# A change to a kernel

A Trainium2 kernel in raw Bass. Each change is traced through the code before it is run; then its result is given, and at the end why.

## The inputs

From the reference program:

~~~python
D_MODEL = 1024
BATCH = 1
SEQ = 2048
DEPTH = 1
DEC_BATCH = 8
DEC_SEQ = 1
PAST_LEN = 4096
PAGE_SIZE = 128
GLA_HEADS = 4
GLA_DV = D_MODEL // 2 // GLA_HEADS
GLA_DK = GLA_DV // 2
GLA_WIDTH = GLA_HEADS * GLA_DV
GLA_KWIDTH = GLA_HEADS * GLA_DK
GLA_RANK = 16
GLA_TAU = 16.0
GLA_CHUNK = 64
SWA_HEADS = 8
SWA_HD = 64
SWA_KV_HEADS = 2
SWA_GROUP = SWA_HEADS // SWA_KV_HEADS
SWA_WIDTH = SWA_HEADS * SWA_HD
SWA_KVWIDTH = SWA_KV_HEADS * SWA_HD
WINDOW = 128
MIX_WIDTH = GLA_WIDTH + SWA_WIDTH
EPS = 1e-6
NEG_INF = -1e30
SPLITS = (GLA_KWIDTH, GLA_KWIDTH, GLA_WIDTH, GLA_WIDTH, GLA_RANK,
          SWA_WIDTH, SWA_KVWIDTH, SWA_KVWIDTH, SWA_WIDTH)
IN_WIDTH = sum(SPLITS)
SPLIT_POINTS = [int(o) for o in np.cumsum(SPLITS)[:-1]]
kernel_name = "hymba_gla_swa_sink_step"
_drawn_inputs = setup_inputs
def setup_inputs(seed: int = 0) -> dict:
    key = jax.random.key(seed)
    ks = jax.random.split(key, 16)
    w_buf = min(WINDOW, PAST_LEN)
    f32 = jnp.float32
    return {
        "x_prompt": jax.random.normal(ks[0], (BATCH, SEQ, D_MODEL), f32),
        "x_sample": jax.random.normal(ks[1], (DEC_BATCH, DEC_SEQ, D_MODEL), f32),
        "state_gla": 0.5 * jax.random.normal(ks[2], (DEPTH, DEC_BATCH, GLA_HEADS, GLA_DK, GLA_DV), f32),
        "cache_win_k": jax.random.normal(ks[3], (DEPTH, DEC_BATCH, w_buf, SWA_KV_HEADS, SWA_HD), f32),
        "cache_win_v": jax.random.normal(ks[4], (DEPTH, DEC_BATCH, w_buf, SWA_KV_HEADS, SWA_HD), f32),
        "norm_in": 1.0 + 0.01 * jax.random.normal(ks[5], (DEPTH, D_MODEL), f32),
        "w_in": jax.random.normal(ks[6], (DEPTH, D_MODEL, IN_WIDTH), f32) * D_MODEL ** -0.5,
        "w_gate_up": jax.random.normal(ks[7], (DEPTH, GLA_RANK, GLA_KWIDTH), f32) * GLA_RANK ** -0.5,
        "b_gate": 0.1 * jax.random.normal(ks[8], (DEPTH, GLA_KWIDTH), f32),
        "gla_norm": 1.0 + 0.01 * jax.random.normal(ks[9], (DEPTH, GLA_DV), f32),
        "attn_sinks": 0.5 * jax.random.normal(ks[10], (DEPTH, SWA_HEADS), f32),
        "w_out": jax.random.normal(ks[11], (DEPTH, MIX_WIDTH, D_MODEL), f32) * MIX_WIDTH ** -0.5,
        "norm_f": 1.0 + 0.01 * jax.random.normal(ks[12], (D_MODEL,), f32),
    }
def setup_inputs(seed=0):
    import zlib
    import numpy as np
    out = dict(_drawn_inputs(seed))
    spreads = {}
    factors = {'norm_in': 3.645, 'gla_norm': 40.334, 'attn_sinks': 64.0, 'norm_f': 33.31}
    for name, (base, spread) in spreads.items():
        noise = np.random.default_rng([zlib.crc32(name.encode()), seed]).standard_normal(out[name].shape)
        drawn = base * np.exp(spread * noise) if base else spread * noise
        out[name] = __import__('jax').numpy.asarray(drawn.astype(out[name].dtype))
    for name, factor in factors.items():
        out[name] = (out[name] * factor).astype(out[name].dtype)
    return out
~~~

## The kernel

This version passes the check below. Parts that the changes do not touch are left out, as marked.

~~~python
from contextlib import ExitStack
import concourse.bass as bass
from concourse import mybir
F32 = mybir.dt.float32
F16 = mybir.dt.float16
BF16 = mybir.dt.bfloat16
I32 = mybir.dt.int32
ALU = mybir.AluOpType
ACT = mybir.ActivationFunctionType
AX = mybir.AxisListType
P = 128
D = 1024
# ... lines 13 to 19 left out
FT = HG * DK // P
KVH, GRP, HD = 2, 4, 64
# ... lines 22 to 42 left out
class Tile:
    def __init__(self, off, j=None):
        self.off, self.j = off, j
# ... lines 46 to 52 left out
    def static(self):
        return self.j is None
    @property
    def tokens(self):
        return NS if self.static and self.off == NT else P
    @property
    def sample(self):
        return self.static and self.off == NT
class Events:
    def __init__(self, sem, names):
        self.sem, self.names = sem, names
    def at(self, name, t):
        return t.n * len(self.names) + (self.names.index(name) + 1)
    def wait(self, eng, name, t):
        if not (t.static and t.off < 0):
            eng.wait_ge(self.sem, self.at(name, t))
class Ring:
    def __init__(self, banks, full, freed, order, tail=None, head=None):
        self.banks, self.full, self.freed, self.order = banks, full, freed, order
        self.tail = order if tail is None else tail
        self.head = [(u, n) for n in range(2) for u, _ in order] if head is None else head
# ... lines 74 to 77 left out
    def _in_head(self, t):
        return t.static and t.off < 2
    def bank(self, name, t):
        if self._in_head(t):
            return self.banks[self.head.index((name, t.off)) % 2]
        return self.banks[(len(self.order) * t.p + self._index(name, t)) % 2]
    def wait_full(self, eng, name, t):
        if self._in_head(t):
            eng.wait_ge(self.full, self.head.index((name, t.off)) + 1)
        else:
            eng.wait_ge(self.full, t.n * len(self.order) + (self._index(name, t) + 1))
    def wait_freed(self, eng, name, t):
        who = dict(self._list(t))[name]
        if self._in_head(t):
            before = self.head[:self.head.index((name, t.off)) + 1]
            eng.wait_ge(self.freed[who], sum(1 for u, _ in before if dict(self.order)[u] == who))
            return
        total = sum(1 for _, w in self.order if w == who)
        rank = [u for u, w in self._list(t) if w == who].index(name) + 1
        eng.wait_ge(self.freed[who], t.n * total + rank)
    def wait_free(self, eng, name, t):
        if self._in_head(t):
            i = self.head.index((name, t.off))
            if i >= 2:
                before, n = self.head[i - 2]
# ... lines 103 to 109 left out
def bcast(ap, axis, n):
    ap = ap.unsqueeze(axis)
    shape = list(ap.shape)
    shape[axis] = n
    return ap.broadcast_to(shape)
def hymba_step_kernel(nc, xT_d, xq_d, xsT_d, xs_d, w_d, gin_d, gout_d, wgu_d, bg_d, sink_d, normf_d, normfT_d,
                      state_d, kcT_d, vc_d, sinks_s_d, ident_d, tri_d, lvl_d, leafscan_d, band_d,
                      y_d, ys_d, Sp_d, kp_d, vp_d, Ss_d, ksT_d, vs_d):
    with ExitStack() as ctx:
        def sb(name, shape, dt=F32):
            return ctx.enter_context(nc.sbuf_tensor(name, shape, dt))
        def sem(name):
            return ctx.enter_context(nc.semaphore(name))
# ... lines 123 to 141 left out
        flex = sb("flex", [P, 8192])
        stage = [flex[:, 4096 * s:4096 * s + 4096] for s in range(2)]
        stage += [w[:, :, :].rearrange("p d c -> p (d c)").bitcast(F32) for w in (wo_hi, wo_lo)]
        at = [0]
        def part(n):
            at[0] += n
            return flex[:, at[0] - n:at[0]]
        xres = part(D)
        QE = part(4 * FT * P).rearrange("p (l f h c) -> p l f h c", l=4, f=FT, h=2)
        gates = part(D)
        PT = part(2 * 2 * P).rearrange("p (h k c) -> p h k c", h=2, k=2)
        KST = part(HG * DK)
        at[0] = 4096
        EX = part(8 * FT * P).rearrange("p (s f c) -> p s f c", s=8, f=FT)
        PR = part(2 * 2 * 2 * P).rearrange("p (s h c) -> p s h c", s=2, h=2)
        QL = part(FT * P).rearrange("p (f c) -> p f c", f=FT)
        AT = part(HG * P).rearrange("p (h c) -> p h c", h=HG)
        bsum = part(FT * P).rearrange("p (f c) -> p f c", f=FT)
        assert at[0] <= 8192
        lsum = sb("decay_sum_leaf", [P, FT, P])
        ogT_hi = sb("ogT_hi", [P, DT, P], F16)
        ogT_lo = sb("ogT_lo", [P, DT, P], F16)
# ... lines 164 to 170 stand in the diff
        leafscan = sb("leaf_scan", [P, 2, P])
        diag = sb("rstd_diag", [P, P])
        gin = sb("norm_in", [P, DT])
        gout = sb("gla_norm", [P, DT])
        wgu = sb("w_gate_up", [RANK, HG * DK])
        bg = sb("b_gate", [P, FT])
        sink = sb("sinks", [P, 8])
        nsink = sb("neg_sinks", [P, 8])
        wabs = sb("w_abs", [P, 2, DT])
        wcol = sb("w_col", [P, 4])
        gs = sb("w_scale", [P, 2, DT])
        inv = sb("inv_scale", [P, NG])
        invq = sb("inv_scale_q", [P, 2])
        ones = sb("ones", [P, 1])
        xst = sb("x_stat", [P, 2, 8])
        ost = sb("o_stat", [P, 8, HG])
        hst = sb("h_stat", [P, 8])
        wst = sb("win_stat", [P, 6, 8])
        amax = sb("row_max", [P, 4])
        isc = sb("row_unscale", [P, 2])
# ... lines 191 to 199 left out
        tail_out = sem("tail_out")
        w_row = sem("w_rowmax_done")
        w_max = sem("w_max_done")
        w_scaled = sem("w_scale_done")
        w_dve = sem("w_dve_steps")
        w_hi_done = sem("w_hi_done")
        w_lo_done = sem("w_lo_done")
        w_lo_pool = sem("w_lo_pool")
        w_in_place = sem("w_scaled_in_place")
        w_hi_pool = sem("w_hi_for_pool")
        first_in = sem("first_in")
        ones_set = sem("ones_set")
        init = sem("init_done")
        pj = Ring(banks[0:2], sem("proj_full"), {"act": sem("proj_freed_act"), "dve": sem("proj_freed_dve")},
                  [("bc", "dve"), ("gqk", "act"), ("sq", "act"), ("sklow", "dve"), ("gv", "dve"),
                   ("gg", "act"), ("sg", "act")],
                  [("bc", "dve"), ("gqk", "act"), ("sq", "act"), ("sklow", "dve"), ("gv", "dve"), ("low", "act"),
                   ("gates", "act"), ("z", "dve"), ("kt", "dve"), ("kv0", "dve"), ("kv1", "dve"), ("sc0", "dve"),
                   ("sc1", "dve"), ("kv2", "dve"), ("kv3", "dve"), ("pT", "dve"), ("pv", "dve"), ("o", "dve"),
                   ("ss", "dve"), ("y", "dve"), ("hs", "dve")],
# ... lines 220 to 226 stand in the diff
                  [("glT", "act"), ("z", "dve"), ("pt0", "dve"), ("pt1", "act"), ("pt2", "act"), ("pt3", "act"),
                   ("KST", "act"), ("SU", "dve"), ("og0", "dve"), ("og1", "dve")])
        act_u = Events(sem("act_norm"), ["ssq", "ln", "exp", "hi"])
        dve_u = Events(sem("dve_norm"), ["ms", "n0", "n1", "rstd", "diag", "lo"])
        act_g = Events(sem("act_gla"), ["az", "ez", "l1", "E"])
        dve_g = Events(sem("dve_gla"), ["mz", "la", "lc", "scan", "Q", "QF", "L16"])
# ... lines 233 to 240 stand in the diff
                                        "gsc1", "isc", "hms", "hn0", "hn1", "hr", "y"])
        act_o = Events(sem("act_out"), ["oss", "oln", "oexp", "hi0", "hi1", "hss", "hln", "hexp"])
        kT_in = sem("sample_keys_in")
        v_in = sem("sample_values_in")
        state_in = sem("sample_state_in")
        sx_in = sem("sample_x_in")
        smp = {"act": Events(sem("sample_act"), ["az", "ez", "l1", "a", "exp", "oln", "oexp", "hln", "hexp"]),
               "dve": Events(sem("sample_dve"), [
                   "mz", "km", "qz", "q2", "la", "kT", "qsz", "qs", "mx0", "mx", "nm", "esi", "sum", "den", "rden",
                   "pn", "sq", "n0", "n1", "rstd", "on", "gg", "am", "amc", "rsc", "rscs", "og", "hi", "lo",
                   "isc", "h0", "h1", "hsq", "hsum", "hn0", "hn1", "hr", "hn", "out"]),
               "pool": Events(sem("sample_pool"), ["am"])}
        w_at = [0]
        def wpart(n):
            w_at[0] += n
            return w_region[:, w_at[0] - n:w_at[0]]
        s_state = wpart(NS * FT * DV).rearrange("p (b f c) -> p b f c", b=NS, f=FT)
        s_kT = wpart(NS * P).rearrange("p (b c) -> p b c", b=NS)
        s_v = wpart(NS * P).rearrange("p (b c) -> p b c", b=NS)
        s_km = wpart(NS * HG * DK).rearrange("p (b c) -> p b c", b=NS)[0:NS]
# ... lines 261 to 284 left out
        def head(u, i):
            return (u // 2 * 2 + i) * KVH + u % 2
# ... lines 287 to 306 left out
        def _(sp):
            def load_x(t):
                n = t.tokens
                if not (t.static and t.off < 1):
# ... lines 311 to 316 left out
                if not (t.static and t.off < 1):
# ... lines 318 to 335 left out
            for dst, src in ((gout[:, :], gout_d), (wgu[:, :], wgu_d), (bg[:, :], bg_d), (sink[:, :], sink_d), (normf[:, :], normf_d),
                             (leafmask[:, :], tri_d), (lvlmask[:, :, :], lvl_d), (leafscan[:, :, :], leafscan_d),
                             (band[:, :, :], band_d), (s_sink[:, 0:1], sinks_s_d),
# ... lines 339 to 345 left out
            def body(t):
                n = t.tokens
                if not (t.static and t.off == 0):
                    sp.wait_ge(y_out, t.n * 16)
                sp.dma_start(xres, xq_d[bass.ds(t.n, 1)].rearrange("a p c -> (a p) c")).then_inc(xres_in, 16)
                if not (t.static and t.off + 2 > NT):
# ... lines 352 to 386 left out
        def _(pe):
# ... lines 388 to 413 left out
            def proj(t, name):
                if t.static and t.off <= 1:
# ... lines 416 to 419 left out
                dve_u.wait(pe, "lo", t)
                bank = pj.bank(name, t)
                if name == "gqk":
                    mm = features(t, bank, 0, COL[name], 4)
                elif name == "sq":
                    mm = features(t, bank, 0, COL[name], 4)
                elif name == "gates":
                    mm = features(t, bank, 0, COL["gg"], DT, step=NS)
                elif name == "sklow":
                    features(t, bank, 0, COL[name], 1)
                    mm = rows(t, bank, P, COL[name] + P, P + RANK)
                else:
                    mm = rows(t, bank, 0, COL[name], 512)
                mm.then_inc(pj.full, 1)
            def scores(t, pair):
                units = [f"s{2 * pair + h}" for h in range(KVH)]
                for name in units:
                    at_ring.wait_free(pe, name, t)
                if pair == 0:
                    pj.wait_freed(pe, "sq", t)
# ... lines 440 to 461 stand in the diff
                        c = (2 * i + kb) * P
                        tp = nc.tensor.transpose(bank[:, c:c + P], PR[:, u % 2, i, kb * P:kb * P + P], ident[:, :])
                tp.then_inc(tr.full, 1)
            def values(t, u):
                if u == 0 and not (t.static and t.off == 0):
                    dve_o.wait(pe, "sg", t + -1)
                tr.wait_freed(pe, f"pt{u}", t)
                h = u % 2
                for i in range(2):
                    c = (u // 2 * 2 + i) * P + h * HD
                    for kb in range(2):
                        mm = nc.tensor.matmul(accS[:, c:c + HD], PT[:, i, kb, :],
                                              vwin[:, t.p, kb, h * HD:h * HD + HD], start=kb == 0, stop=kb == 1)
                mm.then_inc(pe_pv.sem, 1)
            def turn_low(t):
                tr.wait_free(pe, "glT", t)
                pj.wait_freed(pe, "sklow", t)
                nc.tensor.transpose(tr.bank("glT", t)[0:RANK, 0:P], glow[:, t.p, :], ident[:, :]).then_inc(tr.full, 1)
            def gate_up(t):
                tr.wait_free(pe, "z", t)
# ... lines 482 to 487 left out
            def leaf_scores(t):
                for h in range(2):
                    at_ring.wait_free(pe, f"leaf{h}", t)
                dve_g.wait(pe, "QF", t)
                for f in range(FT):
                    for h in range(2):
                        r = h * DK
                        mm = nc.tensor.matmul(at_ring.bank(f"leaf{h}", t)[:, f * P:f * P + P],
                                              EX[r:r + DK, S_LEAFK, f, :], QL[r:r + DK, f, :], start=True, stop=True)
                        if f == FT - 1:
                            mm.then_inc(at_ring.full, 1)
            def level_scores(t, name, l0):
                at_ring.wait_free(pe, name, t)
                bank = at_ring.bank(name, t)
                for l in range(2):
                    for f in range(FT):
                        c = (l * FT + f) * P
                        mm = nc.tensor.matmul(bank[:, c:c + P], EX[:, l0 + l, f, :],
                                              QE[:, l0 + l, f].rearrange("p h c -> p (h c)"), start=True, stop=True)
                mm.then_inc(at_ring.full, 1)
            def turn_keys(t):
                tr.wait_free(pe, "KST", t)
                dve_g.wait(pe, "QF", t)
                for f in range(FT):
                    tp = nc.tensor.transpose(tr.bank("KST", t)[:, f * P:f * P + P], EX[:, S_STATE, f, :], ident[:, :])
                tp.then_inc(tr.full, 1)
            def gla_out(t):
                if not (t.static and t.off == 0):
                    dve_o.wait(pe, "gg", t + -1)
                    tr.wait_freed(pe, "SU", t + -1)
                at_ring.wait_freed(pe, "L2", t)
                pj.wait_freed(pe, "gv", t)
                for f in range(FT):
                    nc.tensor.matmul(accG[:, f * 2 * DV:(f + 1) * 2 * DV], EX[:, S_INTER, f, :],
                                     S_bd[:, f].rearrange("p h c -> p (h c)"), start=f == 0, stop=False,
                                     skip_group_check=True)
                for h in range(HG):
                    mm = nc.tensor.matmul(accG[:, h * DV:h * DV + DV], AT[:, h, :],
                                          gv[:, t.p, h * DV:h * DV + DV], start=False, stop=h == HG - 1,
                                          skip_group_check=True)
# ... lines 528 to 537 left out
            def turn_out(t, g):
# ... lines 539 to 543 left out
                for k in range(4):
                    c = (4 * g + k) * P
                    tp = nc.tensor.transpose(bank[:, k * P:k * P + n], gates[0:n, c:c + P], ident[0:n, 0:n])
                tp.then_inc(tr.full, 1)
            def out_proj(t, g):
                n = t.tokens
                name = f"y{g}"
                at_ring.wait_free(pe, name, t)
                if g == 0:
                    tr.wait_freed(pe, "og1", t)
                    if t.static and t.off == 0:
# ... lines 555 to 557 left out
                split_product(at_ring.bank(name, t)[0:n, :],
                              [(ogT_hi[:, f, 0:n], ogT_lo[:, f, 0:n], wo_hi[:, f, c:c + 512], wo_lo[:, f, c:c + 512])
                               for f in range(DT)]).then_inc(at_ring.full, 1)
# ... lines 561 to 564 left out
            def s_turn_low():
                bank = s_begin("low")
                pj.wait_freed(pe, "sklow", S)
                nc.tensor.transpose(bank[0:RANK, 0:NS], glow[0:NS, S.p, :], ident[0:NS, 0:NS]).then_inc(pj.full, 1)
# ... lines 569 to 575 left out
            def s_turn_keys():
                bank = s_begin("kt")
                for f in range(FT):
                    tp = nc.tensor.transpose(bank[0:NS, f * P:f * P + P], gk[:, S.p, f, 0:NS], ident[:, :])
# ... lines 580 to 596 left out
            def s_turn_probs():
                bank = s_begin("pT")
                after(pe, "dve_pn")
                for b in range(NS):
                    tp = nc.tensor.transpose(bank[:, 8 * b:8 * b + 8], s_p[:, b, :], ident[0:8, 0:8])
# ... lines 602 to 634 left out
            for name, n in pj.head[:-4]:
# ... lines 636 to 639 left out
            pe.wait_ge(init, 1)
            def body(t):
                nxt = t + 1
                early = t.static and t.off == 0
                turn_low(t)
                if early:
# ... lines 646 to 652 left out
                if early:
# ... lines 654 to 660 left out
                if not early:
# ... lines 662 to 671 left out
                if not early:
# ... lines 673 to 679 left out
                if not (t.static and t.off + 2 > NT):
# ... lines 681 to 728 left out
        def _(act):
# ... lines 730 to 733 left out
            def norm_rows(t):
# ... lines 735 to 738 left out
                nc.scalar.activation(s[:, 3:4], s[:, 2:3], ACT.Exp, scale=-0.5).then_inc(act_u.sem, 1)
            def split_u(t):
                n = t.tokens
                pj.wait_freed(act, "bc", t)
                if not (t.static and t.off < 2):
                    pj.wait_full(act, "sg", t + -2)
                nc.scalar.copy(u_hi[:, t.p, :, 0:n], xT[:, :, 0:n]).then_inc(act_u.sem, 1)
            def take_qk(t):
# ... lines 747 to 749 left out
                nc.scalar.activation(gq[:, t.p, :, 0:n], bank[:, 0:2, 0:n], ACT.Identity, scale=invq[:, 0:1])
                nc.scalar.activation(gk[:, t.p, :, 0:n], bank[:, 2:4, 0:n], ACT.Identity,
                                     scale=inv[:, 0:1]).then_inc(pj.freed["act"], 1)
            def take_sq(t):
# ... lines 754 to 756 left out
                nc.scalar.activation(sq[:, t.p, :, 0:n], bank[:, :, 0:n], ACT.Identity,
                                     scale=invq[:, 1:2]).then_inc(pj.freed["act"], 1)
            def take_gate(t, g):
                n, name = t.tokens, ("gg", "sg")[g]
                pj.wait_full(act, name, t)
                if g == 0 and not (t.static and t.off == 0):
                    tr.wait_full(act, "og1", t + -1)
                nc.scalar.activation(gates[0:n, g * 512:g * 512 + 512], pj.bank(name, t)[0:n, :], ACT.Silu,
                                     scale=inv[0:n, 4 + g:5 + g]).then_inc(pj.freed["act"], 1)
            def take_low(t):
                tr.wait_full(act, "glT", t)
                nc.scalar.copy(glT[:, :], tr.bank("glT", t)[0:RANK, 0:P]).then_inc(tr.freed["act"], 1)
            def log_gate(t):
                tr.wait_freed(act, "z", t)
                nc.scalar.activation(EX[:, 1], EX[:, 0], ACT.Abs).then_inc(act_g.sem, 1)
                act_g.wait(act, "az", t)
                nc.scalar.activation(EX[:, 1], EX[:, 1], ACT.Exp, scale=-1.0).then_inc(act_g.sem, 1)
                act_g.wait(act, "ez", t)
                nc.scalar.activation(EX[:, 1], EX[:, 1], ACT.Ln, bias=1.0).then_inc(act_g.sem, 1)
            def decays(t):
                dve_g.wait(act, "scan", t)
                nc.scalar.activation(EX[:, S_INTER], bsum[:, :, :], ACT.Exp, scale=1 / TAU)
                nc.scalar.activation(dec[:, :].unsqueeze(2), bsum[:, :, P - 1:P], ACT.Exp, scale=1 / TAU)
                pool_g.wait(act, "D", t)
# ... lines 781 to 799 stand in the diff
                nc.scalar.copy(PT[:, :, :, :].rearrange("p a b c -> p (a b c)"),
                               tr.bank(f"pt{f}", t)[:, :]).then_inc(tr.freed["act"], 1)
            def sink_term(t):
                dve_w.wait(act, "esi", t)
                nc.scalar.activation(wst[:, 2, :], wst[:, 2, :], ACT.Exp).then_inc(act_w.sem, 1)
            def take_kst(t):
                tr.wait_full(act, "KST", t)
                nc.scalar.copy(KST[:, :], tr.bank("KST", t)[:, 0:2 * P]).then_inc(tr.freed["act"], 1)
            def head_norm(t):
                n = t.tokens
                pe_o.wait(act, "o", t)
                for h in range(HG):
                    sq_ = nc.scalar.activation(junk[0:n, h * DV:h * DV + DV], accG[0:n, h * DV:h * DV + DV], ACT.Square,
                                               accum_out=ost[0:n, 0, h:h + 1])
                sq_.then_inc(act_o.sem, 1)
                dve_o.wait(act, "oms", t)
                nc.scalar.activation(ost[0:n, 2, :], ost[0:n, 1, :], ACT.Ln).then_inc(act_o.sem, 1)
                act_o.wait(act, "oln", t)
                nc.scalar.activation(ost[0:n, 3, :], ost[0:n, 2, :], ACT.Exp, scale=-0.5).then_inc(act_o.sem, 1)
            def take_out(t, g):
# ... lines 820 to 823 left out
            def final_norm(t):
                n = t.tokens
                at_ring.wait_freed(act, "y1", t)
# ... lines 827 to 831 left out
                nc.scalar.activation(hst[0:n, 3:4], hst[0:n, 2:3], ACT.Exp, scale=-0.5).then_inc(act_o.sem, 1)
            def split_w(g):
# ... lines 834 to 838 left out
                for d in range(DVE_TILES[g]):
                    h = nc.scalar.activation(hi[:, d], src[:, d], ACT.Identity, scale=gs[:, g % 2, d:d + 1])
                h.then_inc(w_hi_done, 1)
                for d in range(DVE_TILES[g], DT):
                    h = nc.scalar.activation(src[:, d], src[:, d], ACT.Identity, scale=gs[:, g % 2, d:d + 1])
# ... lines 844 to 849 left out
            def s_low():
                pj.wait_full(act, "low", S)
                nc.scalar.copy(glT[:, 0:NS], pj.bank("low", S)[0:RANK, 0:NS]).then_inc(pj.freed["act"], 1)
            def s_take_gates():
                pj.wait_full(act, "gates", S)
                bank = pj.bank("gates", S)[:, 0:DT * NS].rearrange("p (d b) -> p d b", d=DT)
                nc.scalar.activation(s_gates[:, 0:4], bank[:, 0:4], ACT.Silu, scale=inv[:, 4:5])
                nc.scalar.activation(s_gates[:, 4:8], bank[:, 4:8], ACT.Silu, scale=inv[:, 5:6]
                                     ).then_inc(pj.freed["act"], 1)
                nc.scalar.preload_act_table_set(LOG_EXP_SET)
            def s_log_gate():
# ... lines 861 to 863 left out
                s_step(s_z[:, 1], s_z[:, 1], ACT.Exp, scale=-1.0)
                after(act, "act_ez")
                s_step(s_z[:, 1], s_z[:, 1], ACT.Ln, bias=1.0)
            def s_decay():
                after(act, "dve_la")
                s_step(s_z[:, 4], s_z[:, 3], ACT.Exp, scale=1 / TAU)
            def s_probs():
                after(act, "dve_esi")
                pj.wait_freed(act, "sc1", S)
                nc.scalar.activation(s_p, s_p, ACT.Exp)
                s_step(s_st[:, 3, :], s_st[:, 2, :], ACT.Exp)
            def s_rsqrt(x, ln, out, ready, names):
# ... lines 876 to 878 left out
                s_step(out, ln, ACT.Exp, scale=-0.5)
            for dst, src in ((ident[:, :], ident_d), (gin[:, :], gin_d)):
# ... lines 881 to 885 left out
            for g in range(NG):
                if g == NG - 1:
# ... lines 888 to 890 left out
                    probs(Tile(0), 0)
                    probs(Tile(0), 1)
# ... lines 893 to 905 left out
            def body(t):
                nxt = t + 1
                early = t.static and t.off == 0
                if not early:
# ... lines 910 to 912 left out
                    probs(t, 0)
                    probs(t, 1)
                    take_sq(nxt)
                decays(t)
                if early:
                    act.wait_ge(w_lo_done, NG)
                    act.wait_ge(w_lo_pool, NG)
                probs(t, 2)
                take_pt(t, 1)
                probs(t, 3)
# ... lines 923 to 925 left out
                if early:
# ... lines 927 to 930 left out
                if not (t.static and t.off + 2 > NT):
# ... lines 932 to 935 left out
                if not (t.static and t.off + 2 > NT):
# ... lines 937 to 940 left out
                if not (t.static and t.off + 2 > NT):
# ... lines 942 to 948 left out
            probs(t, 0)
            probs(t, 1)
            take_sq(S)
            decays(t)
            probs(t, 2)
            take_pt(t, 1)
            probs(t, 3)
# ... lines 956 to 971 left out
        def _(dve):
            V = nc.vector
            def rsqrt_step(ev, names, a, y0, tmp, y, t, gain=1.0):
# ... lines 975 to 979 left out
                V.scalar_tensor_tensor(out=y, in0=tmp, scalar=1.5 * gain, in1=y0, op0=ALU.add,
                                       op1=ALU.mult).then_inc(ev.sem, 1)
                ev.wait(dve, names[2], t)
            def mean_square(t):
                s = xst[0:t.tokens, t.p]
                act_u.wait(dve, "ssq", t)
                V.tensor_scalar(s[:, 1:2], s[:, 0:1], 1.0 / D, EPS, ALU.mult, ALU.add).then_inc(dve_u.sem, 1)
            def norm_x(t):
# ... lines 988 to 990 left out
                if not (t.static and t.off == 0):
                    pj.wait_full(dve, "bc", t + -1)
                V.tensor_scalar(diag[0:n, 0:n], ident[0:n, 0:n], s[:, 5:6], None, ALU.mult).then_inc(dve_u.sem, 1)
            def scale_u(t):
# ... lines 995 to 997 left out
                V.tensor_tensor(xT[:, :, 0:n], xT[:, :, 0:n], bcast(pj.bank("bc", t)[:, 0:n], 1, DT),
                                ALU.mult).then_inc(pj.freed["dve"], 1)
# ... lines 1000 to 1004 left out
            def take_kv(t):
# ... lines 1006 to 1014 left out
                V.tensor_scalar(glow[0:n, t.p, :], bank[0:n, 2 * P:2 * P + RANK], inv[0:n, 2:3], None,
                                ALU.mult).then_inc(pj.freed["dve"], 1)
            def take_gv(t):
                n = t.tokens
                pj.wait_full(dve, "gv", t)
                V.tensor_scalar(gv[0:n, t.p, :], pj.bank("gv", t)[0:n, :], inv[0:n, 3:4], None,
                                ALU.mult).then_inc(pj.freed["dve"], 1)
            def take_z(t):
                tr.wait_full(dve, "z", t)
                bank = tr.bank("z", t)
                for f in range(FT):
                    z = V.tensor_scalar(EX[:, 0, f, :], bank[:, f * P:f * P + P], bg[:, f:f + 1], None, ALU.add)
                z.then_inc(tr.freed["dve"], 1)
                tr.wait_freed(dve, "z", t)
                V.tensor_scalar(EX[:, 2], EX[:, 0], 0.0, None, ALU.min).then_inc(dve_g.sem, 1)
            def sums(t):
# ... lines 1031 to 1036 left out
                for f in range(FT):
                    V.tensor_tensor_scan(bsum[:, f, :], leafscan[:, 0, :], EX[:, 2, f, :], 0.0, ALU.mult, ALU.add)
                    sc = V.tensor_tensor_scan(lsum[:, f, :], leafscan[:, 1, :], EX[:, 3, f, :], 0.0, ALU.mult, ALU.add)
                sc.then_inc(dve_g.sem, 1)
            def factors(t):
                act_g.wait(dve, "E", t)
                for l, s in enumerate(LEVELS):
                    for h in range(2):
                        r = h * DK
                        late = lambda ap: ap.rearrange("p f (b c) -> p f b c", c=2 * s)[:, :, :, s:2 * s]
                        V.tensor_tensor(QE[r:r + DK, l, :, h, :].rearrange("p f (b c) -> p f b c", c=s),
# ... lines 1048 to 1051 left out
                V.tensor_tensor(EX[:, 0:6], EX[:, 0:6], bcast(gk[:, t.p], 1, 6), ALU.mult).then_inc(dve_g.sem, 1)
            def assemble_leaves(t):
                for h in range(2):
                    at_ring.wait_full(dve, f"leaf{h}", t)
                    V.tensor_tensor(heads_of(h), at_ring.bank(f"leaf{h}", t)[:, 0:FT * P].rearrange(
                        "p (f c) -> p f c", f=FT), bcast(leafmask[:, :], 1, FT), ALU.mult
                                    ).then_inc(at_ring.freed["dve"], 1)
            def assemble_levels(t):
                at_ring.wait_freed(dve, "leaf1", t)
                at_ring.wait_full(dve, "L1", t)
                lv = at_ring.bank("L1", t)[:, :].rearrange("p (l h c) -> p l h c", l=2, h=HG)
                V.tensor_copy(AT[0:64, :, 64:128], lv[0:64, 0])
                V.tensor_copy(AT[0:32, :, 32:64], lv[0:32, 1, :, 0:32])
                V.tensor_copy(AT[64:96, :, 96:128], lv[64:96, 1, :, 32:64]).then_inc(at_ring.freed["dve"], 1)
                at_ring.wait_freed(dve, "L1", t)
                at_ring.wait_full(dve, "L2", t)
                if not (t.static and t.off == 0):
                    pe_pv.wait(dve, "pv3", t + -1)
                V.tensor_copy(kwin[:, 1 - t.p, 0:P], kwin[:, t.p, P:2 * P])
                masked_copy(t, 2).then_inc(dve_g.sem, 1)
                dve_g.wait(dve, "L16", t)
                V.tensor_copy(vwin[:, 1 - t.p, 0, :], vwin[:, t.p, 1, :]).then_inc(win_kept.sem, 1)
                masked_copy(t, 3).then_inc(at_ring.freed["dve"], 1)
            def heads_of(h):
                return AT.rearrange("p (f h) c -> p f h c", h=2)[:, :, h, :]
            def masked_copy(t, l):
                s = LEVELS[l]
                return V.copy_predicated(
                    AT.rearrange("p h (b c) -> p h b c", c=2 * s)[:, :, :, s:2 * s],
                    bcast(lvlmask[:, l, :].bitcast(I32).rearrange("p (b c) -> p b c", c=s), 1, HG),
                    at_ring.bank("L2", t)[:, (l - 2) * 256:(l - 1) * 256].rearrange(
                        "p (h b c) -> p h b c", h=HG, c=s))
            def update_state(t):
                tr.wait_full(dve, "SU", t)
                bank = tr.bank("SU", t)
                for h in range(HG):
                    r, f = DK * (h % 2), h // 2
                    s = S_bd[r:r + DK, f, h % 2, :]
# ... lines 1090 to 1104 stand in the diff
                    pe_pv.wait(dve, f"pv{f - 1}", t)
                elif not (t.static and t.off == 0):
                    pe_pv.wait(dve, "pv3", t + -1)
# ... lines 1108 to 1114 stand in the diff
                dve_w.wait(dve, "den", t)
                V.reciprocal(wst[:, 5, :], wst[:, 4, :]).then_inc(dve_w.sem, 1)
            def gate_window(t):
                n = t.tokens
                pool_w.wait(dve, "gs", t)
                pe_pv.wait(dve, "pv3", t)
                V.tensor_tensor(gates[0:n, 512:1024], gates[0:n, 512:1024], accS[0:n, :], ALU.mult
                                ).then_inc(dve_o.sem, 1)
                dve_o.wait(dve, "sg", t)
                V.tensor_reduce(amax[0:n, 0:1], gates[0:n, 512:1024], AX.X, ALU.max, apply_absolute_value=True
                                ).then_inc(dve_o.sem, 1)
            def mean_heads(t):
                o = ost[0:t.tokens]
                act_o.wait(dve, "oss", t)
                V.tensor_scalar(o[:, 1, :], o[:, 0, :], 1.0 / DV, EPS, ALU.mult, ALU.add).then_inc(dve_o.sem, 1)
            def gate_gla(t):
                n = t.tokens
                o = ost[0:n]
                act_o.wait(dve, "oexp", t)
                rsqrt_step(dve_o, ["on0", "on1", "orstd"], o[:, 1, :], o[:, 3, :], o[:, 4, :], o[:, 5, :], t)
# ... lines 1135 to 1140 left out
            def scale_rows(t):
# ... lines 1142 to 1144 left out
                V.tensor_reduce(a[:, 1:2], gates[0:n, 0:512], AX.X, ALU.max, apply_absolute_value=True
# ... lines 1146 to 1157 left out
            def take_out(t, g):
# ... lines 1159 to 1161 left out
                V.tensor_tensor(ogT_lo[:, 4 * g:4 * g + 4, 0:n], bank[:, :, 0:n], ogT_hi[:, 4 * g:4 * g + 4, 0:n],
                                ALU.subtract).then_inc(tr.freed["dve"], 1)
            def residual(t, groups=range(OUT_GROUPS)):
# ... lines 1165 to 1167 left out
                for g in groups:
                    at_ring.wait_full(dve, f"y{g}", t)
                    x = xres[0:n, g * 512:g * 512 + 512]
                    V.scalar_tensor_tensor(out=x, in0=at_ring.bank(f"y{g}", t)[0:n, :], scalar=isc[0:n, g:g + 1],
                                           in1=x, op0=ALU.mult, op1=ALU.add).then_inc(at_ring.freed["dve"], 1)
            def final_norm(t):
# ... lines 1174 to 1176 left out
                V.tensor_scalar(h[:, 1:2], h[:, 0:1], 1.0 / D, EPS, ALU.mult, ALU.add).then_inc(dve_o.sem, 1)
# ... lines 1178 to 1183 left out
            def max_w(g):
# ... lines 1185 to 1188 left out
                V.tensor_reduce(wabs[:, s, :], staged(g), AX.X, ALU.max, apply_absolute_value=True).then_inc(w_dve, 1)
# ... lines 1190 to 1192 left out
                V.tensor_reduce(wcol[:, 0:1], wabs[:, s, :], AX.X, ALU.max, apply_absolute_value=True
# ... lines 1194 to 1216 left out
            def s_freed(ins):
                ins.then_inc(pj.freed["dve"], 1)
            def s_take_z():
                pj.wait_full(dve, "z", S)
                for f in range(FT):
                    z = V.tensor_scalar(s_z[:, 0, f, :], pj.bank("z", S)[:, f * NS:f * NS + NS], bg[:, f:f + 1], None,
                                        ALU.add)
# ... lines 1224 to 1226 left out
            def s_take_keys():
# ... lines 1228 to 1230 left out
                s_done(V.tensor_tensor(s_km, bcast(s_kt, 1, NS), bcast(ident[0:NS, 0:NS], 2, HG * DK), ALU.mult))
# ... lines 1232 to 1251 left out
            def s_row_max():
                for i in range(2):
                    pj.wait_full(dve, f"sc{i}", S)
                    s_done(V.tensor_reduce(s_st[:, 0, 4 * i:4 * i + 4], pj.bank(f"sc{i}", S)[0:8, :].rearrange(
                        "p (b c) -> p b c", b=4), AX.X, ALU.max, negate=True))
# ... lines 1257 to 1259 left out
                for i in range(2):
                    s_freed(V.tensor_tensor(s_p[:, 4 * i:4 * i + 4, :], pj.bank(f"sc{i}", S)[0:8, :].rearrange(
                        "p (b c) -> p b c", b=4), bcast(s_st[:, 1, 4 * i:4 * i + 4], 2, P), ALU.add))
                s_done(V.tensor_scalar(s_st[:, 2, :], s_st[:, 1, :], s_sink[:, 0:1], None, ALU.add))
            def s_normalise():
                after(dve, "act_exp")
                s_done(V.tensor_reduce(s_st[:, 4, :], s_p, AX.X, ALU.add))
                after(dve, "dve_sum")
                s_done(V.tensor_tensor(s_st[:, 5, :], s_st[:, 4, :], s_st[:, 3, :], ALU.add))
# ... lines 1269 to 1271 left out
                s_done(V.tensor_tensor(s_p, s_p, bcast(s_st[:, 6, :], 2, P), ALU.mult))
            def s_states(r):
# ... lines 1274 to 1277 left out
                for b in range(2):
                    for f in range(FT):
                        s = s_state[:, 2 * r + b, f, :]
                        c = (2 * b + f) * DV
                        up = V.scalar_tensor_tensor(out=s, in0=s, scalar=s_z[:, 4, f, 2 * r + b:2 * r + b + 1],
                                                    in1=pj.bank(f"kv{r}", S)[:, c:c + DV], op0=ALU.mult, op1=ALU.add)
# ... lines 1284 to 1295 left out
            def s_squares():
# ... lines 1297 to 1302 left out
                s_freed(V.tensor_scalar(s_on[:, 1, :], pj.bank("ss", S)[:, 0:NS * HG], 1.0 / DV, EPS, ALU.mult,
                                        ALU.add))
# ... lines 1305 to 1312 left out
            def s_split_out():
                after(dve, "dve_gg")
                pj.wait_freed(dve, "pv", S)
                s_done(V.tensor_reduce(s_am[:, 0, :], s_og.rearrange("p d b -> p b d"), AX.X, ALU.max,
# ... lines 1317 to 1324 left out
                s_done(V.tensor_tensor(s_og, s_og, bcast(s_am[:, 4, :], 1, DT), ALU.mult))
# ... lines 1326 to 1330 left out
            def s_residual():
# ... lines 1332 to 1334 left out
                s_freed(V.tensor_tensor(s_y, pj.bank("y", S)[:, 0:DT * NS].rearrange("p (d b) -> p d b", d=DT),
                                        bcast(s_am[:, 5, :], 1, DT), ALU.mult))
                pj.wait_freed(dve, "y", S)
                half = DT // OUT_GROUPS
                for g in range(OUT_GROUPS):
                    k = slice(g * half, g * half + half)
                    s_done(V.scalar_tensor_tensor(out=s_y[:, k], in0=s_y[:, k],
                                                  scalar=inv[:, len(GROUPS) + g:len(GROUPS) + g + 1], in1=s_x[:, k],
                                                  op0=ALU.mult, op1=ALU.add))
# ... lines 1344 to 1346 left out
                s_done(V.tensor_reduce(s_hn[:, 0, :], s_h2.rearrange("p d b -> p b d"), AX.X, ALU.add))
                pj.wait_full(dve, "hs", S)
                s_freed(V.tensor_scalar(s_hn[:, 1, :], pj.bank("hs", S)[:, 0:NS], 1.0 / D, EPS, ALU.mult, ALU.add))
            def s_final_norm():
# ... lines 1351 to 1353 left out
                s_done(V.tensor_tensor(s_y, s_y, bcast(s_hn[:, 5, :], 1, DT), ALU.mult))
                after(dve, "dve_hn")
                s_done(V.tensor_tensor(s_y, s_y, bcast(normfT[:, :], 2, NS), ALU.mult))
# ... lines 1357 to 1362 left out
            scale_w(0)
            split_u(Tile(0))
            max_w(1)
            for g in range(NG):
                if g == NG - 1:
                    dve.wait_ge(w_lo_done, g)
                    dve.wait_ge(w_lo_pool, g)
                    take_z(Tile(0))
                    row_max(Tile(0), 0)
                    row_max(Tile(0), 1)
                    sums(Tile(0))
                lo_w(g, 0, 2)
                if g + 1 < NG:
                    scale_w(g + 1)
                lo_w(g, 2, DVE_TILES[g])
                if g == 2:
                    split_u(Tile(1))
                if g + 2 < NG:
                    max_w(g + 2)
                if g == 0:
# ... lines 1383 to 1389 stand in the diff
                    V.memset(vwin[:, 0, 0, :], 0.0)
                    V.memset(S_bd[:, :, :, :], 0.0).then_inc(init, 1)
                    norm_x(Tile(1))
                    scale_u(Tile(1))
                if g == 2:
                    take_kv(Tile(0))
                if g == 4:
                    take_gv(Tile(0))
                    take_kv(Tile(1))
                if g == 5:
# ... lines 1400 to 1406 stand in the diff
                if not early:
                    take_z(t)
                    row_max(t, 0)
                    row_max(t, 1)
                    sums(t)
# ... lines 1412 to 1417 stand in the diff
                assemble_leaves(t)
                denominators(t)
                assemble_levels(t)
                if not early:
                    take_gv(nxt)
                if not (t.static and t.off + 2 > NT):
                    mean_square(t + 2)
                gate_window(t)
                mean_heads(t)
                update_state(t)
                gate_gla(t)
                scale_rows(t)
                take_out(t, 0)
                take_out(t, 1)
                if not (t.static and t.off + 2 > NT):
                    norm_x(t + 2)
                if not (t.static and t.off + 2 > NT):
                    scale_u(t + 2)
                    split_u(t + 2)
                residual(t)
# ... lines 1438 to 1441 left out
            row_max(t, 0)
            row_max(t, 1)
# ... lines 1444 to 1446 left out
            row_max(t, 2)
            row_max(t, 3)
# ... lines 1449 to 1482 left out
        def _(pool):
# ... lines 1484 to 1503 left out
            def gates_over_sums(t):
                dve_w.wait(pool, "rden", t)
                pj.wait_freed(pool, "sg", t)
                g = gates[:, 512:1024].rearrange("p (h c) -> p h c", h=8)
                G.tensor_tensor(g, g, bcast(wst[:, 5, :], 2, HD), ALU.mult).then_inc(pool_w.sem, 1)
# ... lines 1509 to 1516 left out
            def body(t):
                if not (t.static and t.off == 0):
# ... lines 1519 to 1531 left out
def kernel(**inputs):
# ... lines 1533 to 1557 left out
    band = np.stack([np.where(ok, 0.0, -1e30), np.where(ok & (key >= P), 0.0, -1e30)], 1)
    arrays = {
# ... lines 1560 to 1575 left out
        "ident": np.eye(P, dtype=np.float32),
# ... lines 1577 to 1579 left out
        "band": band.astype(ml_dtypes.bfloat16),
# ... lines 1581 to 1602 left out
~~~

## The check

Each version is built for the chip and then run in the instruction-level simulator with its race detector on. The run must end, and the outputs must be finite and agree with the reference within bounds. A version can fail by a data race, a semaphore race, a deadlock, NaN or inf, wrong values, a read of memory that it has not written, or a refusal by the build. The simulator fills memory that was never written with NaN and refuses most reads of bytes that still belong to an earlier tile.

## Change 1, to the kernel above

~~~diff
--- before.py
+++ after.py
@@ -164,7 +164,6 @@
         junk = sb("junk", [P, D], BF16)
         glT = sb("g_lowT", [RANK, P])
         ident = sb("ident", [P, P])
-        ident_b = sb("ident_bf16", [P, P], BF16)
         band = sb("band_bf16", [P, 2, 2 * P], BF16)
         leafmask = sb("leaf_mask", [P, P])
         lvlmask = sb("level_mask", [P, 4, DK])
@@ -220,7 +219,7 @@
                   [("bc", 0), ("gqk", 0), ("bc", 1), ("sq", 0), ("sklow", 0), ("gqk", 1), ("sq", 1), ("gv", 0),
                    ("sklow", 1), ("gv", 1), ("gg", 0), ("sg", 0), ("gg", 1), ("sg", 1)])
         at_ring = Ring(banks[2:4], sem("attn_full"), {"act": sem("attn_freed_act"), "dve": sem("attn_freed_dve")},
-                       [("s0", "act"), ("s1", "act"), ("s2", "act"), ("s3", "act"),
+                       [("s0", "dve"), ("s1", "dve"), ("s2", "dve"), ("s3", "dve"),
                         ("leaf0", "dve"), ("leaf1", "dve"), ("L1", "dve"), ("L2", "dve"),
                         ("y0", "dve"), ("y1", "dve")])
         tr = Ring(banks[4:6], sem("turn_full"), {"act": sem("turn_freed_act"), "dve": sem("turn_freed_dve")},
@@ -233,8 +232,8 @@
         pool_g = Events(sem("pool_gla"), ["D"])
         pool_w = Events(sem("pool_win"), ["gs"])
         win_kept = Events(sem("window_kept"), ["win"])
-        dve_w = Events(sem("dve_win"), ["mx0", "nm0", "mx1", "nm1", "mx2", "nm2", "mx3", "nm3", "esi", "den", "rden"])
-        act_w = Events(sem("act_win"), ["es"])
+        dve_w = Events(sem("dve_win"), ["esi", "den", "rden"])
+        act_w = Events(sem("act_win"), ["p0", "p1", "p2", "p3", "es"])
         pe_pv = Events(sem("pe_pv"), ["pv0", "pv1", "pv2", "pv3"])
         pe_o = Events(sem("pe_gla_out"), ["o"])
         dve_o = Events(sem("dve_out"), ["sg", "amw", "oms", "on0", "on1", "orstd", "gg", "am", "amc", "rsc", "gsc0",
@@ -440,22 +439,18 @@
                     pj.wait_freed(pe, "sklow", t)
                     if not (t.static and t.off == 0):
                         win_kept.wait(pe, "win", t + -1)
-                first = 1 if t.static and t.off == 0 else 0
-                for name in units:
-                    nc.tensor.matmul(at_ring.bank(name, t)[:, :].rearrange("p (h c) -> p h c", h=2), ident_b[:, :],
-                                     bcast(band[:, first], 1, 2), start=True, stop=False, skip_group_check=True)
                 for i in range(2):
                     for h, name in enumerate(units):
                         r = h * HD
                         mm = nc.tensor.matmul(at_ring.bank(name, t)[:, i * 2 * P:(i + 1) * 2 * P],
                                               sq[r:r + HD, t.p, 2 * pair + i, :], kwin[r:r + HD, t.p, :],
-                                              start=False, stop=True, skip_group_check=True)
+                                              start=True, stop=True)
                         if i == 1:
                             mm.then_inc(at_ring.full, 1)
             def turn_probs(t, u):
                 name = f"pt{u}"
                 tr.wait_free(pe, name, t)
-                at_ring.wait_freed(pe, f"s{u}", t)
+                act_w.wait(pe, f"p{u}", t)
                 bank = tr.bank(name, t)
                 for i in range(2):
                     for kb in range(2):
@@ -781,19 +776,13 @@
                 nc.scalar.activation(EX[:, S_LEAFK], EX[:, S_LEAFQ], ACT.Exp, scale=-1 / TAU)
                 nc.scalar.activation(EX[:, 0:5], EX[:, 0:5], ACT.Exp, scale=1 / TAU)
                 nc.scalar.activation(EX[:, S_LEAFQ], EX[:, S_LEAFQ], ACT.Exp, scale=1 / TAU).then_inc(act_g.sem, 1)
-            def probs(t, f):
-                name = f"s{f}"
-                bank = at_ring.bank(name, t)
-                dve_w.wait(act, f"nm{f}", t)
-                if f >= 2:
-                    tr.wait_full(act, f"pt{f - 2}", t)
-                elif not (t.static and t.off == 0):
-                    tr.wait_full(act, f"pt{f + 2}", t + -1)
+            def probs(t, u):
+                at_ring.wait_freed(act, f"s{u}", t)
                 for i in range(2):
-                    k = head(f, i)
-                    e = nc.scalar.activation(PR[:, f % 2, i, :], bank[:, i * 2 * P:(i + 1) * 2 * P], ACT.Exp,
+                    k = head(u, i)
+                    e = nc.scalar.activation(PR[:, u % 2, i, :], PR[:, u % 2, i, :], ACT.Exp, scale=-1.0,
                                              bias=wst[:, 0, k:k + 1], accum_out=wst[:, 1, k:k + 1])
-                e.then_inc(at_ring.freed["act"], 1)
+                e.then_inc(act_w.sem, 1)
             def take_pt(t, f):
                 tr.wait_full(act, f"pt{f}", t)
                 pe_pv.wait(act, f"pv{f - 1}", t)
@@ -1090,15 +1079,20 @@
                     up = V.scalar_tensor_tensor(out=s, in0=s, scalar=dec[r:r + DK, f:f + 1],
                                                 in1=bank[r:r + DK, f * DV:f * DV + DV], op0=ALU.mult, op1=ALU.add)
                 up.then_inc(tr.freed["dve"], 1)
-            def row_max(t, f):
-                at_ring.wait_full(dve, f"s{f}", t)
-                k = head(f, 0)
-                V.tensor_reduce(wst[:, 3, k:k + 3:2],
-                                at_ring.bank(f"s{f}", t)[:, :].rearrange("p (h c) -> p h c", h=2),
-                                AX.X, ALU.max, negate=True).then_inc(dve_w.sem, 1)
-                dve_w.wait(dve, f"mx{f}", t)
-                V.tensor_tensor(wst[:, 0, k:k + 3:2], wst[:, 3, k:k + 3:2], nsink[:, k:k + 3:2],
-                                ALU.min).then_inc(dve_w.sem, 1)
+            def row_max(t, u):
+                at_ring.wait_full(dve, f"s{u}", t)
+                if u >= 2:
+                    tr.wait_full(dve, f"pt{u - 2}", t)
+                elif not (t.static and t.off == 0):
+                    tr.wait_full(dve, f"pt{u + 2}", t + -1)
+                first = 1 if t.static and t.off == 0 else 0
+                V.tensor_copy(wst[:, 3, u:u + 1], nsink[:, u:u + 1])
+                for i in range(2):
+                    k = head(u, i)
+                    m = V.tensor_tensor_reduce(PR[:, u % 2, i, :], at_ring.bank(f"s{u}", t)[:, i * 2 * P:(i + 1) * 2 * P],
+                                               band[:, first], -1.0, nsink[:, k:k + 1], ALU.add, ALU.min,
+                                               wst[:, 0, k:k + 1])
+                m.then_inc(at_ring.freed["dve"], 1)
             def take_pt(t, f):
                 tr.wait_full(dve, f"pt{f}", t)
                 if f > 0:
@@ -1108,7 +1102,7 @@
                 V.tensor_copy(PT[:, :, :, :].rearrange("p a b c -> p (a b c)"),
                               tr.bank(f"pt{f}", t)[:, :]).then_inc(tr.freed["dve"], 1)
             def denominators(t):
-                dve_w.wait(dve, "nm3", t)
+                at_ring.wait_freed(dve, "s3", t)
                 V.tensor_tensor(wst[:, 2, :], wst[:, 0, :], sink[:, :], ALU.add).then_inc(dve_w.sem, 1)
                 act_w.wait(dve, "es", t)
                 V.tensor_tensor(wst[:, 4, :], wst[:, 1, :], wst[:, 2, :], ALU.add).then_inc(dve_w.sem, 1)
@@ -1383,7 +1377,6 @@
                     mean_square(Tile(1))
                 if g == 1:
                     dve.wait_ge(const_in, 16 * 11)
-                    V.tensor_copy(ident_b[:, :], ident[:, :])
                     V.tensor_scalar(s_sink[:, 1:2], s_sink[:, 0:1], -1.0, None, ALU.mult)
                     V.tensor_scalar(nsink[:, :], sink[:, :], -1.0, None, ALU.mult)
                     V.memset(kwin[:, 0, 0:P], 0.0)
@@ -1400,7 +1393,7 @@
                     take_gv(Tile(1))
             dve.wait_ge(w_lo_done, NG)
             dve.wait_ge(w_lo_pool, NG)
-            V.memset(QE, 0.0)
+            V.memset(QE, 0.0).then_inc(init, 1)
             def body(t):
                 nxt = t + 1
                 early = t.static and t.off == 0
@@ -1412,6 +1405,8 @@
                 take_pt(t, 0)
                 row_max(t, 2)
                 row_max(t, 3)
+                if early:
+                    dve.wait_ge(init, 2)
                 factors(t)
                 if not early:
                     take_kv(nxt)
~~~

### Trace

1. Hunks in order.
- `ident_b` is removed: [P, P] BF16, 256 bytes per partition.
- `at_ring` s0 to s3 are freed by "dve" instead of "act" (banks 2:4).
- `dve_w` shrinks to esi, den, rden. `act_w` grows to p0 to p3, es.
- `scores` loses the band matmuls. The remaining ones have `start=True, stop=True`.
- `turn_probs` waits for `act_w` p{u}.
- `probs` runs in place on PR with scale -1.0 and increments `act_w`.
- `row_max` copies one `nsink` column to `wst[:, 3, u]`, then runs two `tensor_tensor_reduce` from PSUM and `band` into PR, with the accumulator to `wst[:, 0, k]`.
- `denominators` waits for freed s3.
- The `ident_b` copy goes. The QE memset increments `init`, and the early body waits for `init` 2.

2. Does the arithmetic still give softmax with a sink? The operands are ADD, scale -1.0, MIN and initial `nsink[:, k:k + 1]`. Read as PR = -(s + band), the accumulator is min(-max(s + band), -sink), which equals the old `mx` followed by `ALU.min` with `nsink`. Then `probs` computes exp(-PR + wst0) = exp(s + band - m). A masked entry has PR = 1e30, never the minimum, and gives exp(-1e30) = 0. This rests on scale applying after the add. The Trainium skill does not say, but the -1.0 in `probs` agrees with that reading.

3. Indices. `head(u, i)` gives for u=0: 0, 2; u=1: 1, 3; u=2: 4, 6; u=3: 5, 7. The old slice `k:k + 3:2` from head(f, 0) gives the same pairs. All eight columns of `wst[:, 0]` and `wst[:, 1]` are written per tile. `wst[:, 3, 0:4]` receives a copy that no printed line reads.

4. Operand legality. in0 is [128, 256] fp32 in one PSUM bank and in1 is `band[:, first]`, [128, 256] bf16 in SBUF. That is a single PSUM tensor input, which the PSUM page allows. The output is fp32 in SBUF, so there is no narrow PSUM write. The initial value is a [P, 1] fp32 pointer. Everything starts at partition 0. Nothing here refuses.

5. Who fills `band` before VectorE reads it? The constant list holds `band`, and VectorE passes `dve.wait_ge(const_in, 16 * 11)` at g == 1, long before `row_max(Tile(0), 0)` at g == NG - 1. `nsink` is written at g == 1 too, followed by increments and waits on other steps. The source list is partly left out, but `leafmask`, `leafscan` and `sink` from it are also read on VectorE under this wait.

6. Ring counts. VectorE now frees all ten names of `at_ring`. For tile n, s0 is 10n+1, s3 is 10n+4, leaf0 10n+5, L2 10n+8, y1 10n+10. VectorE program order is row_max 0 to 3, leaf0, leaf1, L1, L2 (`masked_copy(t, 3)`), then `residual` y0, y1. Tile 0 starts with s0, s1 in the prologue, s2 in the body. A middle tile starts `row_max(t, 0)` after `residual(t-1)`. The last printed tail calls row_max 0, 1, 2, 3 in order. `wait_freed` uses `total` = 10 and the rank in the same order, so the numbers agree. All increments come from one strict FIFO engine.

7. Event counts. `dve_w`: esi 3n+1, den 3n+2, rden 3n+3. The removed increments and removed waits go together, and `denominators` now uses freed s3 at 10n+4. `act_w`: p0 5n+1 through p3 5n+4, es 5n+5. `probs` 0 to 3 come in that order; the `sink_term` call stands in left-out lines. It waits for esi, which VectorE issues only after s3 is freed. On ScalarE it must follow `probs(t, 3)` if the old kernel was to sum all of `wst[:, 1]` after es.

8. PR overwritten too soon? PR has two slots. `row_max(t, 2)` writes slot 0 after `tr.wait_full(dve, "pt0", t)`, meaning TensorE finished reading it, and p0 preceded that read. `row_max(t, 3)` waits for pt1, and `row_max(t, 0)` for pt2 of t-1. Tile 0 has no earlier reader. ScalarE then waits for freed s{u}, whose increment sits on the i=1 instruction, so i=0 of the same FIFO is done. TensorE waits for p{u}. The chain is VectorE, ScalarE, TensorE, VectorE, closed each time.

9. PR and weight staging. PR lies at flex 6144 to 7167, in stage 1. The first write moved from ScalarE to VectorE. VectorE has just passed `dve.wait_ge(w_lo_done, g)` and the `w_lo_pool` wait, and `take_z(Tile(0))` writes EX in the same half immediately before. The same release therefore covers PR, provided the last group is staged elsewhere, which EX needs equally.

10. `wst` reuse. `row_max(t+1, 0)` overwrites `wst[:, 0]` after VectorE's own `denominators(t)`, which waited for es and so for all `probs(t)`. `probs(t+1, 0)` overwrites `wst[:, 1]` only after freed s0 of t+1, behind the den step. The esi step reads `wst[:, 0]` on the same engine. The Vector page warns that such a read can be stale, and `at_ring.wait_freed(dve, "s3", t)` supplies the semaphore.

11. New cycle? `row_max(t, 3)` holds VectorE until pt1 is full, in front of `factors`. TensorE's `turn_probs(t, 1)` needs p1 and the bank of z, both given earlier. Could TensorE place it behind `leaf_scores`, which needs QF? In the old kernel leaf1 needed s3 freed by `probs(3)`, which waited for pt1 full, so `turn_probs(1)` already precedes `leaf_scores`. A projection that needs `take_kv(nxt)` could stand between, but TensorE's body is left out; no printed line shows it. `row_max(t, 2)` follows `take_pt(t, 0)`, already past pt0.

12. TensorE scores. Each matmul fills its own 256 columns with start and stop, so clearing the bank's bits on i=1 loses no data. Row tile h=0 writes only the even unit's bank and h=1 the odd one's, so different row tiles never meet in a bank. `wait_free` keeps VectorE's reads apart from the next write.

13. `init`. The first increment follows S_bd, the second QE, both on VectorE in order. TensorE's `pe.wait_ge(init, 1)` is met by the first only. The early `dve.wait_ge(init, 2)` is already queued behind both and orders the memset before `factors` writes QE, replacing the order that the dropped mx waits gave. Later tiles skip it without need.

14. Weighing. No fault is found. The riskiest new access is VectorE's write to PR, closed by `tr.wait_full(dve, f"pt{u - 2}", t)`. What remains is the scale order of the fused reduce and the unseen TensorE order. The forecast is a pass.

Verdict before the run: it passes the check (chance of passing: 76 in 100).

### Result

The version passed the check.

## Why change 1 passed

A near version failed with a data race:

~~~text
RaceCondition: Single-core race (core 0)
WRITE(flex) without proper synchronization with prior op WRITE(flex) which is DVE instruction #138, but this WRITE is only synchronized with DVE instructions through #137.
Prior Instruction I-5183 : DVE Memset wait:S[w_lo_pool]>=8 out=[dt.float32@flex_set+1024:[[8192, 128], [1, 1024]]] mode=Const constant=0 
Current Instruction I-5195 : DVE TensorTensor wait:S[act_gla]>=4 out=[dt.float32@flex_set+1024:[[8192, 64], [128, 2], [1, 64]]] in=[dt.float32@gla_q_set+64:[[512, 64], [128, 2], [1, 64]], dt.float32@flex_set+4160:[[8192, 64], [128, 2], [1, 64]]] op=AluOpType.mult 
~~~

From that version to this one:

~~~diff
--- before.py
+++ after.py
@@ -1087,4 +1087,5 @@
                     tr.wait_full(dve, f"pt{u + 2}", t + -1)
                 first = 1 if t.static and t.off == 0 else 0
+                V.tensor_copy(wst[:, 3, u:u + 1], nsink[:, u:u + 1])
                 for i in range(2):
                     k = head(u, i)
@@ -1393,5 +1394,5 @@
             dve.wait_ge(w_lo_done, NG)
             dve.wait_ge(w_lo_pool, NG)
-            V.memset(QE, 0.0)
+            V.memset(QE, 0.0).then_inc(init, 1)
             def body(t):
                 nxt = t + 1
@@ -1405,4 +1406,6 @@
                 row_max(t, 2)
                 row_max(t, 3)
+                if early:
+                    dve.wait_ge(init, 2)
                 factors(t)
                 if not early:
~~~

The fragile place is the ordering of `V.memset(QE, 0.0)` against the first writes of `factors` into QE. In the kernel before the change, `row_max(t, 2)` and `row_max(t, 3)` came between them. Each incremented `dve_w` and had VectorE wait on it (`dve_w.wait(dve, f"mx{f}", t)`), so the memset ahead of them on the in-order engine was known to be complete.

The change removes those self-waits. The near version had nothing in their place. Its message names the pair: the Memset on `flex_set+1024`, DVE instruction #138, and a TensorTensor on the same bytes. That TensorTensor waits for `S[act_gla]>=4`, and the message finds it synchronised with DVE only through #137. ScalarE's E step depends on `scan`, issued in `sums` before the memset, so it cannot vouch for it.

This version adds `.then_inc(init, 1)` to the memset and `dve.wait_ge(init, 2)` before `factors`. The `tensor_copy` that it also adds to `row_max` increments no semaphore and does not touch QE, so it does not order this pair. In the printed lines the first increment comes from the `S_bd` memset and the second from QE, so 2 requires both.

The deciding rule comes from the message: a VectorE write needs a synchronised path from the prior write to the same bytes even when both are on that one engine. The Vector page measures stale same-engine reads without a semaphore, not this write pair. The near version's effect on a chip is not run.

The trace in hindsight. The forecast was right. Step 13 decided it: it paired the QE memset with the `init` wait and named the dropped mx waits as the earlier protection. Step 14 ranked the PR write as the riskiest access instead, which is closed too, but the near version broke at QE.

The pass settles in the simulator the guess of step 2 about when -1.0 applies, and the doubt of step 11 about TensorE's left-out order. Step 7's position of `sink_term` and step 9's staging of the last group also rested on left-out lines or an assumption.

To carry over. When a change drops an engine's waits on its own semaphore, list the earlier writes of that engine that those waits also covered, such as a one-time memset, and find for each a wait that reaches past it.
